# A change to a kernel

A Trainium2 kernel in raw Bass. Each change is traced through the code before it is run; then its result is given, and at the end why.

## The inputs

From the reference program:

~~~python
D_MODEL = 1024
BATCH = 1
SEQ = 512
DEPTH = 1
GRID_W = 64
CTX_LEN = 256
D_FF = 2816
MACARON_WEIGHT = 0.5
S5_WIDTH = 512
S5_GROUP = 16
S5_GROUPS = S5_WIDTH // S5_GROUP
S5_STATE = 64
GLA_HEADS = 4
GLA_DK = 64
GLA_DV = 128
GLA_KEY = GLA_HEADS * GLA_DK
GLA_VAL = GLA_HEADS * GLA_DV
GLA_GATE_RANK = 16
GLA_GATE_NORM = 16.0
GLA_CHUNK = 64
N_DIR = 2
N_BRANCH = 2
N_MOD = 9
RMS_EPS = 1e-6
D_IN = S5_WIDTH + 2 * GLA_KEY + 2 * GLA_VAL + N_DIR * GLA_GATE_RANK + N_BRANCH * D_MODEL
kernel_name = 'hybrid_s5_gla_macaron_dit_layer'
f32 = jnp.float32
~~~

The reference program's inputs, by name, type and shape:

~~~text
x: float32 [1, 512, 1024]
c: float32 [1, 1024]
ctx: float32 [1, 256, 1024]
c_ctx: float32 [1024]
ada_w: float32 [1, 1024, 9216]
ada_b: float32 [1, 9216]
ffn1_norm: float32 [1, 1024]
ffn1_w_gate: float32 [1, 1024, 2816]
ffn1_w_up: float32 [1, 1024, 2816]
ffn1_w_down: float32 [1, 2816, 1024]
mix_norm: float32 [1, 1024]
w_in: float32 [1, 1024, 4128]
s5_lambda_re: float32 [1, 2, 32, 64]
s5_lambda_im: float32 [1, 2, 32, 64]
s5_log_dt: float32 [1, 2, 32]
s5_b_re: float32 [1, 2, 32, 64, 16]
s5_b_im: float32 [1, 2, 32, 64, 16]
s5_c_re: float32 [1, 2, 32, 16, 64]
s5_c_im: float32 [1, 2, 32, 16, 64]
s5_d: float32 [1, 512]
s5_glu_w: float32 [1, 512, 512]
s5_glu_b: float32 [1, 512]
s5_out: float32 [1, 512, 1024]
gla_gate_up: float32 [1, 2, 16, 256]
gla_gate_b: float32 [1, 2, 256]
gla_norm: float32 [1, 512]
gla_out: float32 [1, 512, 1024]
w_o: float32 [1, 1024, 1024]
ffn2_norm: float32 [1, 1024]
ffn2_w_gate: float32 [1, 1024, 2816]
ffn2_w_up: float32 [1, 1024, 2816]
ffn2_w_down: float32 [1, 2816, 1024]
final_norm: float32 [1024]
~~~

## The kernel

This version passes the check below. Parts that the changes do not touch are left out, as marked.

~~~python
from contextlib import ExitStack
import math
import numpy as np
import concourse.bass as bass
from concourse import mybir
F32 = mybir.dt.float32
F32R = mybir.dt.float32r
I32 = mybir.dt.int32
ALU = mybir.AluOpType
ACT = mybir.ActivationFunctionType
AX = mybir.AxisListType
P = 128
D = 1024
KD = D // P
# ... lines 15 to 20 left out
NDIR = 2
DG = NDIR * G
# ... lines 23 to 37 left out
SLOTS = 4
# ... lines 39 to 71 left out
ADA_RING0, ADA_RING = 6, 2
ADA_EARLY = 4
# ... lines 74 to 76 left out
    return 2 if g < ADA_BOTH else 1
def ada_added(g, k):
    return sum(KD * ada_vecs(q) for q in range(ADA_START, g)) + k * ada_vecs(g)
def ada_acc0(g):
# ... lines 81 to 86 stand in the diff
    for name, count in parts:
        table[name] = n
        n += count
    table["end"] = n
_number(UNIT, [("ffn1", FFN_UNITS), ("q0", 1), ("q1", 1), ("glr", 1), ("k", 2), ("v", 4), ("u", 4), ("r", 4),
               ("gb", 8), ("ga", 8), ("mb", 4), ("glu", 2), ("ma", 4), ("wo", 8), ("ffn2", FFN_UNITS)])
GLA_ORDER = [("ket", 0, 1), ("sc", 0, 1), ("u", 1, 1), ("kv", 0, 2), ("u", 2, 1), ("z", 2, 1),
             ("ket", 1, 1), ("sc", 1, 1), ("u", 3, 1), ("kv", 1, 2), ("z", 3, 1), ("u", 4, 1), ("out", 1, 4),
             ("ket", 2, 1), ("sc", 2, 1), ("u", 5, 1), ("kv", 2, 2),
             ("ket", 3, 1), ("sc", 3, 1), ("u", 6, 1), ("kv", 3, 2), ("u", 7, 1), ("out", 3, 4)]
GLA_JOBS = sum(count for _, _, count in GLA_ORDER)
# ... lines 98 to 104 stand in the diff
              ("norm3", 1), ("out", 4)])
NADA = 9 * KD
GJ = {("z", 0): JOB["z0"], ("z", 1): JOB["z1"], ("u", 0): JOB["u0"]}
MJ = {key: JOB["merge"] + n for n, key in enumerate(MERGE_ORDER)}
# ... lines 109 to 149 left out
def build(nc, a, out):
# ... lines 151 to 157 left out
    def place(name, shape, dt, at=None):
        size = int(np.prod(shape[1:])) * 4
        off = top[0] if at is None else at
        t = nc.alloc_sbuf_tensor_at(name, shape, dt, offset=off)
        if at is None:
            top[0] += (size + 63) // 64 * 64
        assert off + size <= nc.sbuf_usable_end, (name, off + size)
        return t
    KB = 1024
    w_raw = place("w_raw", [P, SLOTS, 1024], F32)
    w_hi_at = top[0]
    w_hi = place("w_hi", [P, SLOTS, 1024], F32R)
    w_lo_at = top[0]
    w_lo = place("w_lo", [P, SLOTS, 1024], F32R)
    h_at = top[0]
# ... lines 173 to 175 left out
    x = place("x", [P, KD, NT], F32)
    ident = place("ident", [P, P], F32)
    ones = place("ones", [P, P], F32)
# ... lines 179 to 185 stand in the diff
    nsgn = place("nsgn", [P, 1], F32)
    lam8 = place("lam8", [P, 2, DG], F32)
    gn_in = place("gn_in", [4, P], F32)
# ... lines 189 to 193 left out
    scratch_at = top[0]
# ... lines 195 to 201 left out
    ada_at = (nc.sbuf_usable_end - 4 * (ADA_RING + 2) * D) // 64 * 64
# ... lines 203 to 258 left out
    gate_b = place("gate_b", [P, KD, NL], F32, at=h_at)
    mb = place("mb", [P, KD, NL], F32, at=h_at + 16 * KB)
    yb_hi = place("yb_hi", [P, 4, NL], F32R, at=h_at + 32 * KB)
    yb_lo = place("yb_lo", [P, 4, NL], F32R, at=h_at + 40 * KB)
    gate_a = place("gate_a", [P, KD, NL], F32, at=scratch_at)
    m_hi = place("m_hi", [P, KD, NL], F32R, at=scratch_at)
    m_lo = place("m_lo", [P, KD, NL], F32R, at=v_at + 8 * KB)
    x_in = place("x_in", [P, 6, D], F32, at=h_at)
    ada_w0 = place("ada_w0", [P, ADA_RING0, D], F32, at=h_at + 24 * KB)
    ada_hi = place("ada_hi", [P, ADA_EARLY, D], F32, at=w_hi_at)
    ada_lo = place("ada_lo", [P, ADA_EARLY, D], F32, at=w_lo_at)
# ... lines 270 to 281 stand in the diff
        s5p[0] += (int(np.prod(shape[1:])) * 4 + 63) // 64 * 64
        assert s5p[0] <= ada_at, name
        return t
# ... lines 285 to 289 left out
    powers = prep("powers", [P, 2, 9, DG])
    pr, pis = powers[:, 0, :, :], powers[:, 1, :, :]
    pw = prep("pw", [P, 2, 9, 4])
    coef = prep("coef", [P, 2, DG])
# ... lines 294 to 303 left out
    lam_in = place("lam_in", [DG, 2, P], F32, at=s5t_at + 4 * KB)
    out_sb = place("out_sb", [P, 4, D], F32, at=h_at)
    xg = place("xg", [P, KD, NL], F32, at=h_at + 16 * KB)
    ps = nc.alloc_psum_tensor("ps", [P, 8, 512], F32)
    def lat(j):
        return ps[:, 2 * (j % 4), :]
    def ctx_(j):
        return ps[:, 2 * (j % 4) + 1, :]
    def lam_p(c):
        return ps[:, 2 * c + 1, :].rearrange("p (k g) -> p k g", g=DG)
    def scan_part(c, shape):
        return ps[:, 5 + 2 * c, 0:int(np.prod(shape))].rearrange("p (k g) -> p k g", g=DG)
    def turned(c):
        return (lat, ctx_)[c % 2](MJ["yt", c // 2])
    def both(j, n):
# ... lines 319 to 324 stand in the diff
        return ctx_(j)[:, 0:2 * KD].rearrange("p (t v) -> p t v", v=2)
    ADA_COL = 384
    HALF = [slice(0, NL // 2), slice(NL // 2, NL)]
    def rows_half(h):
        return ctx_(JOB["ffn2"] + 2)[:, 2 * h:2 * h + 2]
    def ssq_half(c):
        return ctx_(JOB["ffn2"] + 3)[:, c]
    def rstd_half(h):
        return ctx_(JOB["ffn2"] + h)[:, 0:NL // 2]
    def ssq_lat():
        return ctx_(JOB["glr"])
    def ssq_ctx():
        return ctx_(JOB["glr"] + 1)[:, 0:NC]
# ... lines 338 to 341 left out
    def rstd_lat():
        return ctx_(JOB["q0"])
    def rstd_ctx():
        return ctx_(JOB["q1"])[:, 0:NC]
    with ExitStack() as es:
        def sem(name):
            return es.enter_context(nc.semaphore(name))
        job_done = sem("job_done")
        slot_read = [sem(f"slot_read{s}") for s in range(4)]
        w_here = [sem(f"w_here{s}") for s in range(4)]
        w_split = sem("w_split")
        hi_made = sem("hi_made")
        ada_here0 = [[sem(f"ada_first{g}_{k}") for k in range(KD)] for g in range(2)]
# ... lines 355 to 360 stand in the diff
        vec_in = sem("vec_in")
        s5_in = sem("s5_in")
        s5_own = sem("s5_own")
        s5_in_used = sem("s5_in_used")
        x_here = [sem(f"x_here{t}") for t in range(6)]
        ms_ok = sem("ms_ok")
        root_ok = sem("root_ok")
        root_inv = sem("root_inv")
        shift_ok = sem("shift_ok")
        silu_c = sem("silu_c")
        cols_ok = sem("cols_ok")
# ... lines 372 to 403 left out
        s5_act = sem("s5_act")
# ... lines 405 to 447 left out
        def wait_read(eng, j):
            if j >= 4:
                eng.wait_ge(slot_read[j % 4], j // 4)
        def was_read(eng, j):
            eng.wait_ge(slot_read[j % 4], j // 4 + 1)
        def is_done(eng, j):
            eng.wait_ge(job_done, j + 1)
        S5_LINKS = 4 + 12 + 2
        SMALL = 7
# ... lines 457 to 462 left out
        def _(sp):
            def unit(n, src, view):
                s = n % 4 if isinstance(n, int) else None
                sp.wait_ge(w_split, n + 1)
                sp.dma_start(view, src).then_inc(w_here[s], 16)
            def raw(s, k, c):
                return w_raw[:, s, 0:k * c].rearrange("p (k c) -> p k c", k=k)
            def ada_tile(g, k, first=False):
                s = k % ADA_RING
# ... lines 472 to 476 left out
            for t in range(2):
                sp.dma_start(x_in[:, 4 + t, :], a["ctx"][0, P * t:P * t + P, :]).then_inc(x_here[4 + t], 16)
            for k in range(KD):
# ... lines 480 to 488 stand in the diff
                for d in range(NDIR):
                    for q, name in enumerate(("s5_b_re", "s5_b_im")):
                        src = a[name][0, d, gs].rearrange("g p c -> p g c")
                        sp.dma_start(bm[64 * q:64 * q + 64, d, :, :], src).then_inc(s5_in, 16)
                        sp.dma_start(bms[64 - 64 * q:128 - 64 * q, d, :, :], src).then_inc(s5_in, 16)
                    for q, name in enumerate(("s5_c_re", "s5_c_im", "s5_c_re")):
                        sp.dma_start(c_in[:, d, q, :], a[name][0, d, gs].rearrange("g c p -> (g c) p"))\
                            .then_inc(s5_in, 16)
            def ffn(first, pre, parts, with_ada):
# ... lines 498 to 500 left out
                def seg(part, i):
# ... lines 502 to 507 left out
                    for v in range(2 * tiles):
# ... lines 509 to 512 left out
                        sp.dma_start(raw(s, KD, P), gu_src[v % 2][:, :, bass.ds(i * (SEG * P) + (f0 + v // 2) * P, P)])\
                            .then_inc(w_here[s], 16)
# ... lines 515 to 520 left out
                    for v in range(4):
# ... lines 522 to 526 left out
                        sp.dma_start(raw(s, tiles, 256), wd_src[:, bass.ds(i * SEG + f0, tiles), 256 * v:256 * v + 256])\
                            .then_inc(w_here[s], 16)
# ... lines 529 to 618 left out
        def _(pool):
            pool.sem_inc(w_split, 4)
# ... lines 621 to 627 left out
            def parts(s, cols, made):
# ... lines 629 to 631 left out
                pool.tensor_tensor(w_lo[:, s, 0:cols], w_raw[:, s, 0:cols], w_hi[:, s, 0:cols].bitcast(F32),
                                   ALU.subtract).then_inc(w_split, 1)
            def split(n, cols):
                pool.wait_ge(w_here[n % 4], 16 * (n // 4 + 1))
                is_done(pool, last_user(n - 4))
                parts(n % 4, cols, n + 1)
            def ffn(units, jobs, parts_, fresh):
                def seg(part, i):
                    js = Seg(jobs + part.jobs, part.tiles, part.side)
                    for v in range(part.useg):
# ... lines 642 to 648 stand in the diff
                                user = JOB["wo_b"] + v
                            pool.wait_ge(job_done, i * part.jseg + (user + 1))
                        pool.sem_inc(slot_taken, 1)
                        parts(n % 4, part.tiles * 256 if v >= 2 * part.tiles else 1024, i * part.useg + (n + 1))
# ... lines 653 to 675 left out
        def _(pe):
# ... lines 677 to 692 left out
            def transpose(o, i):
                return pe.transpose(o, i, ident[0:i.shape[0], 0:i.shape[0]])
            pe.wait_ge(consts, 8)
            pe.wait_ge(vec_in, 16 * 9)
            transpose(lat(JOB["vec"])[:, 0:P], vecs[:, :]).then_inc(job_done, 1)
            for k in range(KD):
                j = JOB["x"] + k
                wait_read(pe, j)
                for t in range(6):
                    if k == 0:
                        pe.wait_ge(x_here[t], 16)
                    last = transpose((lat, ctx_)[t // 3](j)[:, P * (t % 3):P * (t % 3) + P], x_in[:, t, P * k:P * k + P])
                last.then_inc(job_done, 1)
            def row_products(g):
# ... lines 707 to 716 stand in the diff
                wait_read(pe, j)
# ... lines 718 to 733 stand in the diff
            for t in range(6):
                o = lat(j)[:, P * t:P * t + P] if t < 4 else ctx_(j)[:, P * (t - 4):P * (t - 3)]
                last = pe.matmul(o, root[:, t:t + 1].to_broadcast([P, P]), ident[:, :], start=True, stop=True)
            last.then_inc(job_done, 1)
            pe.wait_ge(row_ok, 1)
# ... lines 739 to 745 stand in the diff
                if v % 2 == 0:
                    if v == 0:
                        pe.wait_ge(s5_in, i * (16 * 14) + 16 * 14)
                        for d in range(NDIR):
                            for q in range(2):
                                c = (2 * d + q) * P
                                transpose(ctx_(j)[:, c:c + P],
# ... lines 753 to 761 left out
                last.then_inc(job_done, 1)
# ... lines 763 to 768 left out
            def ada_job(g, j):
                pe.wait_ge(acc_ok, ada_added(g, KD))
                wait_read(pe, j)
                ada_sums(ada_cols(j), g).then_inc(job_done, 1)
            def row_sums(j, n):
# ... lines 774 to 778 left out
                last.then_inc(job_done, 1)
            def norm_sum(j, n):
# ... lines 781 to 786 left out
                last.then_inc(job_done, 1)
# ... lines 788 to 793 left out
            def spread(o, tiles, made):
# ... lines 795 to 810 left out
            def first_jobs(units, jobs):
                def part(v, k, c):
# ... lines 813 to 816 left out
                    if k == KD - 1 and c is HALF[1]:
                        last.then_inc(job_done, 1)
# ... lines 819 to 835 left out
            def ffn(units, jobs, parts, n, norms, act_base):
                two = n == NT
                def seg(part, i):
# ... lines 839 to 848 left out
                    for k in range(KD if joint else 0):
                        pe.wait_ge(h_ok, KD * norms + k + 1)
                        for v in range(joint):
# ... lines 852 to 857 left out
                            if k == KD - 1:
                                last.then_inc(job_done, 1)
                    for v in range(joint, 2 * tiles):
# ... lines 861 to 871 left out
                        for k in range(KD):
                            if v == 0 and part.segs == 0:
                                terms.append((h_ok, KD * norms + k + 1))
                            if two:
                                mv = [(h_hi[:, k, 384 * q:384 * q + 384], h_lo[:, k, 384 * q:384 * q + 384],
                                       (lat, ctx_)[q](j)[:, 0:384]) for q in range(2)]
                            else:
                                mv = [(h_hi[:, k, 0:NL], h_lo[:, k, 0:NL], lat(j))]
# ... lines 880 to 887 left out
                        last.then_inc(job_done, 1)
# ... lines 889 to 891 left out
                    def down_step(e, k):
# ... lines 893 to 906 left out
                        if k == tiles - 1:
                            last.then_inc(job_done, 1)
                    def lat_step(e, k):
# ... lines 910 to 920 left out
                        if k == tiles - 1:
                            last.then_inc(job_done, 1)
                    def ctx_step(e):
# ... lines 924 to 931 left out
                        last.then_inc(job_done, 1)
# ... lines 933 to 954 left out
            def tall_terms(name, q, j, toks, c=P):
# ... lines 956 to 958 left out
                for k in range(KD):
                    mv = [(h_hi[:, k, 0:NL], h_lo[:, k, 0:NL], lat(j)[0:c, :])]
# ... lines 961 to 964 left out
            def tall_job(name, q, j, toks, c=P):
                pe.wait_ge(w_split, UNIT[name] + q + 5)
                wait_read(pe, j)
                split_mm(tall_terms(name, q, j, toks, c)).then_inc(job_done, 1)
            def wide_job(name, j, cols, rows):
# ... lines 970 to 972 left out
                for k in range(KD):
# ... lines 974 to 976 left out
                    mv = [(w_hi[:, s, 512 * (k % 2):512 * (k % 2) + 512], w_lo[:, s, 512 * (k % 2):512 * (k % 2) + 512],
                           lat(j)[0:rows, :])]
                    terms.append((cols(h_hi, k), cols(h_lo, k), mv))
                split_mm(terms).then_inc(job_done, 1)
# ... lines 981 to 987 left out
            def contexts(name, q, j, c):
# ... lines 989 to 994 left out
                last.then_inc(job_done, 1)
# ... lines 996 to 1015 left out
            def gate_logits(p):
# ... lines 1017 to 1022 left out
                last.then_inc(job_done, 1)
            pe.wait_ge(small_in, 16 * (SMALL + 2))
# ... lines 1025 to 1032 left out
            for t in range(6):
# ... lines 1034 to 1037 left out
                last.then_inc(job_done, 1)
            for t in range(6):
                was_read(pe, JOB["vt"] + t)
            def turn_keys(p):
# ... lines 1042 to 1047 left out
                last.then_inc(job_done, 1)
            def scores(p):
# ... lines 1050 to 1056 left out
                last.then_inc(job_done, 1)
            def key_values(p):
# ... lines 1059 to 1061 left out
                for half in range(2):
# ... lines 1063 to 1073 left out
                    last.then_inc(job_done, 1)
            def readout(p):
                ti = p // 2
                pe.wait_ge(s_ok, p + 1)
                for t in range(4):
# ... lines 1079 to 1093 left out
                    last.then_inc(job_done, 1)
# ... lines 1095 to 1107 left out
            def turn_u(b, j):
# ... lines 1109 to 1115 left out
                last.then_inc(job_done, 1)
            def state_inputs(b, j):
# ... lines 1118 to 1128 left out
                last.then_inc(job_done, 1)
            def turn_o(c, j):
# ... lines 1131 to 1134 left out
                last.then_inc(job_done, 1)
# ... lines 1136 to 1148 left out
            def outputs(b):
# ... lines 1150 to 1160 left out
                last.then_inc(job_done, 1)
            def turn_y(p):
# ... lines 1163 to 1167 left out
                for c in (2 * p, 2 * p + 1):
                    for t in range(CH):
                        last = transpose(turned(c)[:, LCH * t:LCH * t + LCH], y_tok[:, t, P * c:P * c + P])
                    last.then_inc(*((turned_ok, 1) if c % 2 == 0 else (job_done, 1)))
            def out_product(name, i, j, yh, yl, ready=None):
# ... lines 1173 to 1182 left out
                split_mm(terms).then_inc(job_done, 1)
# ... lines 1184 to 1197 left out
            def out_job(q, j, c):
# ... lines 1199 to 1207 left out
                split_mm(terms).then_inc(job_done, 1)
# ... lines 1209 to 1224 left out
            for t in range(4):
# ... lines 1226 to 1231 left out
                last.then_inc(job_done, 1)
        @block.scalar
        def _(act):
            own = [0]
            def link(ins):
                own[0] += 1
                ins.then_inc(act_own, 1)
                act.wait_ge(act_own, own[0])
# ... lines 1240 to 1248 left out
            for q, name in enumerate(("s5_lambda_re", "s5_lambda_im")):
                for h in range(2):
                    act.dma_start(lam_in[:, q, SP5 * h:SP5 * h + SP5], a[name][0].rearrange("d g p -> (d g) p"))\
                        .then_inc(small_in, 16)
            act.dma_start(s5t[:, 0, :], a["s5_log_dt"][0].rearrange("d g -> (d g)").partition_broadcast(P))\
                .then_inc(small_in, 16)
            act.dma_start(gn_in[:, :], a["gla_norm"][0].rearrange("(r p) -> r p", p=P)).then_inc(small_in, 16)
            act.dma_start(dg5[:, :], a["s5_d"][0].rearrange("(g c) -> c g", c=GC),
                          allow_slow_non_contiguous=True).then_inc(small_in, 16)
            def row_squares(t):
                act.wait_ge(x_here[t], 16)
                act.activation(squares[:, t, :], x_in[:, t, :], ACT.Square, accum_out=root[:, t:t + 1]).then_inc(ms_ok, 1)
            for t in range(3):
                row_squares(t)
            j = JOB["vec"]
            is_done(act, j)
            act.activation(vt[:, :], lat(j)[:, 0:P], ACT.Copy).then_inc(slot_read[j % 4], 1)
            was_read(act, j)
# ... lines 1267 to 1285 stand in the diff
                act.activation(s5t[:, 9, :], s5t[:, 6, :], ACT.Sin).then_inc(s5_act, 1)
                link(act.activation(s5t[:, 10, :], s5t[:, 6, :], ACT.Abs))
                act.activation(s5t[:, 11, :], s5t[:, 10, :], ACT.Sin, bias=halfpi[:, :], scale=-1.0).then_inc(s5_act, 1)
            def s5_side(i, f, j):
                act.wait_ge(b_out, i * 64 + 16 * (f + 1))
                if f == 0:
                    cv = ctx_(j).rearrange("p (d q c) -> p d q c", d=NDIR, q=2)
                    for o, q, sg in ((cm, 0, nsgn), (cms, 1, sgn)):
                        act.activation(o[:, :, :, :].rearrange("p d g c -> p d (g c)"), cv[:, :, q, :], ACT.Copy,
                                       scale=sg[:, 0:1])
                act.activation(bt_sb[:, :, :].rearrange("p g c -> p (g c)"), lat(j), ACT.Copy)\
# ... lines 1297 to 1303 left out
            def norm(q, j, n):
# ... lines 1305 to 1318 left out
                act.wait_ge(cols_ok, q + 1)
# ... lines 1320 to 1327 left out
            def ffn(jobs, parts, n, act_base):
                def seg(part, i):
                    js = Seg(jobs + part.jobs, part.tiles, part.side)
                    g = ADA_START + part.segs + i
                    for f in range(part.tiles):
# ... lines 1333 to 1336 left out
                        act.wait_ge(job_done, (jg + 1) + i * part.jseg)
# ... lines 1338 to 1341 left out
                        if part.side:
                            j = js.side(2 * f)
                            act.wait_ge(job_done, (j + 1) + i * part.jseg)
# ... lines 1345 to 1350 left out
                        act.activation(dst, src, ACT.Copy).then_inc(act_hi_ok, 1)
# ... lines 1352 to 1362 left out
            act.wait_ge(xn_ok, KD)
            act.wait_ge(shift_ok, 1)
            for k in range(KD):
                for c, v in ((slice(0, NL), 0), (slice(NL, NT), 1)):
                    ins = act.activation(h_hi[:, k, c], scaled[:, k, c], ACT.Identity, bias=mod[:, k, v:v + 1])
                ins.then_inc(h_hi_ok, 1)
            act.activation(s5t[:, 1, :], s5t[:, 0, :], ACT.Exp).then_inc(s5_act, 1)
            ffn(JOB["ffn1"], PARTS1, NT, 0)
            act.activation(oms[:, 0:1], eps[:, :], ACT.Sqrt)
            for k in range(KD):
                was_read(act, JOB["norm1"] - 2 * KD + k)
                if k >= 2:
# ... lines 1375 to 1378 left out
            act.activation(root[:, 0:4], rows_lat(), ACT.Sqrt, bias=eps[:, :], scale=1.0 / D).then_inc(root_lat, 1)
# ... lines 1380 to 1384 left out
            act.wait_ge(cols_ok, 2)
# ... lines 1386 to 1394 left out
            act.activation(root[:, 4:6], rows_ctx(), ACT.Sqrt, bias=eps[:, :], scale=1.0 / D).then_inc(root_ctx, 1)
# ... lines 1396 to 1413 left out
            for d in range(2):
                act.dma_start(gate_up[RANK * d:RANK * d + RANK, d, :], a["gla_gate_up"][0, d]).then_inc(small_in, 16)
# ... lines 1416 to 1435 left out
            def take_v(t):
                j = JOB["vt"] + t
                is_done(act, j)
                act.activation(v_sb[:, t, :], lat(j), ACT.Copy).then_inc(slot_read[j % 4], 1)
# ... lines 1440 to 1450 left out
            def take_out(p):
                for t in range(4):
# ... lines 1453 to 1458 left out
                    act.sem_inc(o_ok, 1)
# ... lines 1460 to 1498 left out
            for name, b, j in CHUNK_JOBS:
# ... lines 1500 to 1502 left out
                if name == "ut":
                    act.activation(ut[:, 4 * b:4 * b + 4, :], lat(j)[:, 0:4 * NCH].rearrange("p (g c) -> p g c", g=4),
                                   ACT.Copy).then_inc(slot_read[j % 4], 1)
# ... lines 1506 to 1510 left out
                else:
# ... lines 1512 to 1517 left out
                    act.activation(xs[:, 0:nctx, dgs], ctxs, ACT.Copy).then_inc(slot_read[j % 4], 1)
# ... lines 1519 to 1522 left out
            for c in range(4):
                was_read(act, CJ["ybt", c])
                act.activation(yb_hi[:, c, :], r_sb[:, c, :], ACT.Copy).then_inc(ybh_ok, 1)
# ... lines 1526 to 1533 left out
            for c in range(4):
# ... lines 1535 to 1540 left out
                act.activation(token_order(y32[:, c, :]), src, ACT.Copy).then_inc(yh_ok, 1)
            def gated(c):
                act.wait_ge(ya_ok, c + 1)
                act.activation(ya_hi[:, c, :], lat(MJ["glu", c]), ACT.Copy).then_inc(yah_ok, 1)
            for c in range(4):
                j = MJ["glu", c]
                is_done(act, j)
                act.activation(lat(j), lat(j), ACT.Sigmoid, bias=vt[:, 120 + c:121 + c]).then_inc(glu_sig, 1)
# ... lines 1549 to 1551 left out
            for t in range(KD):
                act.wait_ge(m32_ok, t + 1)
                act.activation(m_hi[:, t, :], lat(JOB["ma"] + t), ACT.Copy).then_inc(mh_ok, 1)
# ... lines 1555 to 1578 left out
            act.wait_ge(cols_ok, 3)
# ... lines 1580 to 1593 left out
            for t in range(4):
                j = JOB["out"] + t
                is_done(act, j)
                act.activation(out_sb[:, t, 0:512], ctx_(j), ACT.Copy, scale=root[:, t:t + 1]).then_inc(out_low, 1)
        @block.vector
        def _(dve):
            own = [0]
            def link(ins):
                own[0] += 1
# ... lines 1603 to 1608 stand in the diff
            dve.memset(nsgn[64:128, :], -1.0).then_inc(consts, 1)
            dve.sem_inc(s5_in_used, 1)
            dve.sem_inc(b_out, 16)
            dve.sem_inc(k_out, 16)
            for q in range(2):
                dve.sem_inc(c_out[q], 16)
            f = [s5t[:, q, :] for q in range(16)]
            dt, lr, li, th = f[1], f[2], f[3], f[6]
            def s5_lambda():
                j = JOB["lam"]
                is_done(dve, j)
                dve.tensor_copy(li, lat(j)[:, DG:2 * DG])
                dve.tensor_copy(gn[:, :], lat(j)[:, P:P + 4])
                TS(lr, lat(j)[:, 0:DG], -1e-4, None, ALU.min).then_inc(slot_read[j % 4], 1)
# ... lines 1623 to 1691 left out
            def s5_b(i, h):
# ... lines 1693 to 1699 left out
                TT(bp[:, :, :, :], bp[:, :, :, :], tmp, ALU.add).then_inc(bp_ok, 1)
            def s5_c(i, h):
# ... lines 1702 to 1708 left out
                TT(o, o, ptmp[:, :, :, :], ALU.subtract).then_inc(bp_ok, 1)
            def s5_lags(i, h, j, read):
# ... lines 1711 to 1717 left out
                TT(kf[:, :, 7, :], src[:, :, 7, :], kf[:, :, 7, :], ALU.add).then_inc(slot_read[j % 4], 1)
# ... lines 1719 to 1722 left out
                TT(kf[:, :, 7, :], kf[:, :, 7, :], tmp, ALU.add).then_inc(k_ok, 1)
            def ada_add(g, k):
                s = k % ADA_RING
                tile = ada_w[:, s, :]
                dve.wait_ge(ada_here[s], (g - ADA_START) * (16 * KD // ADA_RING) + 16 * (k // ADA_RING + 1))
                for v in range(ada_vecs(g)):
                    acc = ada_vec(g, v)
                    if k == 0:
                        TS(acc, tile, cs[:, k, v:v + 1], None, ALU.mult).then_inc(acc_ok, 1)
                    else:
                        dve.wait_ge(acc_ok, ada_added(g, k - 1) + v + 1)
                        STT(acc, tile, cs[:, k, v:v + 1], acc, ALU.mult, ALU.add).then_inc(acc_ok, 1)
# ... lines 1735 to 1740 stand in the diff
                    vt[:, g_row:g_row + 8].unsqueeze(2).to_broadcast([P, 8, n]), ALU.add, ALU.mult).then_inc(cols_ok, 1)
            def add_square(q, k, n):
                q = q - 1
# ... lines 1744 to 1746 left out
                else:
                    dve.wait_ge(ssq_ok, KD * q + k)
                    TT(ssq[:, 0:n], ssq[:, 0:n], silu[:, k % 2, 0:n], ALU.add).then_inc(ssq_ok, 1)
# ... lines 1750 to 1756 left out
            def norm(q, n):
# ... lines 1758 to 1760 left out
                def xn(k):
# ... lines 1762 to 1766 left out
                    if k == KD - 1:
                        dve.wait_ge(xn_ok, KD * q + KD)
                        dve.sem_inc(slot_read[(j + 1) % 4], 1)
                dve.wait_ge(cols_ok, q + 1)
# ... lines 1771 to 1780 left out
            def ffn(jobs, parts, n, q, act_base):
                def seg(part, i):
# ... lines 1783 to 1786 left out
                    def done(j):
                        dve.wait_ge(job_done, (j + 1) + i * part.jseg)
# ... lines 1789 to 1793 left out
                    for f_ in range(tiles):
# ... lines 1795 to 1798 left out
                        if part.side:
                            if f_ == 0:
                                read(js.side(0))
                                dve.sem_inc(s5_in_used, 1)
# ... lines 1803 to 1816 left out
                        TT(lo, up, hi.bitcast(F32), ALU.subtract).then_inc(act_lo_ok, 1)
                        dve.wait_ge(act_lo_ok, i * SEG + (a0 + f_ + 1))
                        dve.sem_inc(slot_read[ju % 4], 1)
# ... lines 1820 to 1882 left out
            def square_sum(k, part, whole, sq, made, done):
# ... lines 1884 to 1886 left out
                else:
                    dve.wait_ge(done, k)
                    TT(part if k + 1 < KD else whole, part, sq, ALU.add).then_inc(done, 1)
# ... lines 1890 to 1897 left out
            def norm_mixer_head():
                dve.wait_ge(spread_done, 1)
                dve.wait_ge(cols_ok, 2)
                mixer_scaled(0)
                mixer_scaled(1)
            def norm_mixer():
                c = slice(0, NL)
                for k in range(KD):
# ... lines 1906 to 1911 left out
                    STT(h_lo[:, k, c], gu[:, k % 2, c], mod[:, 24 + k, 0:1], h_hi[:, k, c].bitcast(F32),
                        ALU.add, ALU.subtract).then_inc(h_ok, 1)
# ... lines 1914 to 1923 left out
                for k in range(KD):
# ... lines 1925 to 1928 left out
                    STT(h_lo[:, k, c], gu[:, k % 2, c], mod[:, 24 + k, 1:2], h_hi[:, k, c].bitcast(F32),
                        ALU.add, ALU.subtract).then_inc(hc_ok, 1)
            def scaled_tile(k, j):
                for c, v in ((slice(0, NL), 0), (slice(NL, NT), 1)):
                    rs = lat(j) if v == 0 else ctx_(j)[:, 0:NC]
                    ins = STT(scaled[:, k, c], x[:, k, c], amul[:, 0, k, v:v + 1], rs, ALU.mult, ALU.mult)
                ins.then_inc(xn_ok, 1)
            for k in range(KD):
# ... lines 1937 to 1949 stand in the diff
            dve.wait_ge(cols_ok, 1)
# ... lines 1951 to 1967 stand in the diff
                for c, v in ((slice(0, NL), 0), (slice(NL, NT), 1)):
# ... lines 1969 to 1974 stand in the diff
            ffn(JOB["ffn1"], PARTS1, NT, 0, 0)
            norm_mixer()
            def cumulate(p):
                ti, d = p // 2, p % 2
                j = GJ["z", p]
                gb_col = vt[:, 124 + 2 * d + ti:125 + 2 * d + ti]
                is_done(dve, j)
                dve.wait_ge(z_a, p + 1)
                link(TS(g_b[:, :].rearrange("p (b c) -> p b c", b=2), both(j, 384), gb_col, 0.0, ALU.add, ALU.min))
                dve.sem_inc(slot_read[j % 4], 1)
                link(TT(g_b[:, :], g_b[:, :], g_a[p % 2][:, :], ALU.subtract))
# ... lines 1986 to 1991 left out
                TT(g_d[:, :].rearrange("p (c t) -> p c t", t=LC), gv[:, :, last:last + 1].to_broadcast([P, 12, LC]),
                   gv, ALU.subtract).then_inc(z_d, 1)
# ... lines 1994 to 2008 left out
            def states(p):
# ... lines 2010 to 2013 left out
                for half in range(2):
# ... lines 2015 to 2034 left out
                    dve.sem_inc(slot_read[j % 4], 1)
                dve.sem_inc(s_ok, 1)
# ... lines 2037 to 2077 left out
            TT(ov, ov, oms[:, :].unsqueeze(2).to_broadcast([P, 16, DV]), ALU.mult).then_inc(ybtok_ok, 1)
# ... lines 2079 to 2088 left out
            def advance(cur, prev, k, shape):
# ... lines 2090 to 2102 left out
                TT(part(1, slice(*low)), rows(prev, high), rows(c_im, high), ALU.mult).then_inc(scan_step, 1)
                TT(part(1, slice(*high)), rows(prev, low), rows(c_im, low), ALU.mult).then_inc(scan_step, 1)
                dve.wait_ge(scan_step, n0 + 1)
                TT(cur, cur, part(0, every), ALU.add).then_inc(scan_step, 1)
                dve.wait_ge(scan_step, n0 + 4)
                TT(cur, cur, part(1, every), ALU.add).then_inc(scan_step, 1)
# ... lines 2109 to 2129 left out
            dve.tensor_copy(hb[:, :, :], xs[:, NC // CH - 1:NC // CH - 1 + LCH, G:DG][:, ::-1, :]).then_inc(states_ok, 1)
            def yb_low(c):
                dve.wait_ge(ybh_ok, c + 1)
                TT(yb_lo[:, c, :], r_sb[:, c, :], yb_hi[:, c, :].bitcast(F32), ALU.subtract).then_inc(yb_ok, 1)
# ... lines 2134 to 2142 left out
            for c in range(4):
                dve.wait_ge(yh_ok, c + 1)
                TT(y_lo[:, c, :].rearrange("p (k t) -> p t k", t=CH), turned(c).rearrange("p (t k) -> p t k", t=CH),
                   y_hi[:, c, :].bitcast(F32).rearrange("p (k t) -> p t k", t=CH), ALU.subtract).then_inc(yl_ok, 1)
                if c % 2:
                    dve.wait_ge(yl_ok, c + 1)
                    dve.sem_inc(slot_read[MJ["yt", c // 2] % 4], 1)
            for t in (5, 6):
                take_mb(t)
            def ya_low(c):
                j = MJ["glu", c]
                dve.wait_ge(yah_ok, c + 1)
                TT(ya_lo[:, c, :], lat(j), ya_hi[:, c, :].bitcast(F32), ALU.subtract).then_inc(slot_read[j % 4], 1)
# ... lines 2156 to 2164 left out
            def m_low(t):
                dve.wait_ge(mh_ok, t + 1)
                j = JOB["ma"] + t
                TT(m_lo[:, t, :], lat(j), m_hi[:, t, :].bitcast(F32), ALU.subtract).then_inc(m_ok, 1)
                dve.wait_ge(m_ok, t + 1)
                dve.sem_inc(slot_read[j % 4], 1)
            for t in range(KD):
# ... lines 2172 to 2178 left out
                TT(lat(j), lat(j), mb[:, t, :], ALU.add).then_inc(m32_ok, 1)
# ... lines 2180 to 2191 left out
            def sum_a(k):
# ... lines 2193 to 2196 left out
                else:
                    dve.wait_ge(ssq_ok, KD + k)
                    TT(ssq_half(c) if k + 1 < KD else ssq[:, c], ssq_half(c), silu[:, k % 2, c], ALU.add).then_inc(ssq_ok, 1)
            def sum_b(k):
# ... lines 2201 to 2206 left out
                TT(ssq_half(c) if k < 3 else ssq[:, c], ssq_half(c), silu[:, k % 2, c], ALU.add).then_inc(ssqb_ok, 1)
# ... lines 2208 to 2287 left out
~~~

## The check

Each version is built for the chip and then run in the instruction-level simulator with its race detector on. The run must end, and the outputs must be finite and agree with the reference within bounds. A version can fail by a data race, a semaphore race, a deadlock, NaN or inf, wrong values, a read of memory that it has not written, or a refusal by the build. The simulator fills memory that was never written with NaN and refuses most reads of bytes that still belong to an earlier tile. The race detector takes semaphore waits and drains, with what follows from them, as order. Queue order serves between TensorE's matmuls and transposes, except in the row-tile case below; on another engine it does not order a compute instruction's write after an earlier compute instruction's read, whatever the distance. It also counts as data races, when nothing orders them, two engines on one PSUM bank and 32-partition quadrant, reads included; two matmuls from different row tiles of one tiling mode into one bank and quadrant; and two Pool instructions in which different Q7 cores both read or both write the same 16 partitions, the cores being counted from each operand's start partition. A wait on an engine's compute instruction covers its earlier compute instructions. Most reads of SBUF or PSUM bytes last written under another tensor's name are refused, padding included.

## Change 1, to the kernel above

~~~diff
--- before.py
+++ after.py
@@ -81,6 +81,8 @@
     return 1 if g > ADA_MIX else 0
 def ada_summed(nth):
     return ADA_START if nth == 0 else None if nth == 1 else ADA_START + nth - 1
+STACKED = [(1, k) for k in range(2, 8)] + [(0, 0), (0, 1), (0, 2)]
+HI_RING = 6
 UNIT, JOB = {}, {}
 def _number(table, parts):
     n = 0
@@ -98,7 +100,7 @@
 MERGE_ORDER = [("y", 0), ("y", 1), ("y", 2), ("mb", 0), ("y", 3), ("mb", 1), ("y", 4), ("mb", 2), ("y", 5), ("mb", 3), ("y", 6),
                ("y", 7), ("mb", 4), ("yt", 0), ("yt", 1), ("mb", 5), ("mb", 6), ("glu", 0), ("glu", 1), ("glu", 2), ("glu", 3),
                ("mb", 7)]
-_number(JOB, [("vec", 1), ("x", KD), ("row1", 1), ("lam", 1), ("spread", 1), ("col1", 1), ("row0", 1), ("col0", 1), ("skip", 1),
+_number(JOB, [("vec", 1), ("x", KD), ("row1", 1), ("spread", 1), ("col1", 1), ("row0", 1), ("col0", 1), ("lam", 1), ("skip", 1),
               ("ffn1", FFN1_JOBS), ("norm1", 0), ("q0", 1), ("q1", 1), ("glr", 1), ("k", 2), ("z0", 1), ("z1", 1),
               ("v", 4), ("u0", 1), ("vt", 6), ("gla", GLA_JOBS), ("chunks", 32), ("gb", 8), ("ga", 8), ("merge", len(MERGE_ORDER)),
               ("ma", KD), ("wo", KD), ("ada7", 1), ("wo_b", 4), ("ffn2", FFN2_JOBS),
@@ -179,7 +181,8 @@
     vt = place("vt", [P, P], F32)
     mod = place("mod", [P, NADA, 2], F32)
     amul = place("amul", [P, 3, KD, 2], F32)
-    cs = place("cs", [P, KD, 2], F32)
+    cs = place("cs", [P, KD, 4], F32)
+    cs_parts = place("cs_parts", [P, KD, 4], F32R)
     eps = place("eps", [P, 1], F32)
     halfpi = place("halfpi", [P, 1], F32)
     sgn = place("sgn", [P, 1], F32)
@@ -270,12 +273,19 @@
     ada_last = place("ada_last", [P, KD - ADA_RING0, D], F32, at=scratch_at + 24 * KB)
     squares = place("squares", [P, 6, D], F32, at=scratch_at)
     scaled = place("scaled", [P, KD, NT], F32, at=scratch_at)
-    ada_row = place("ada_row", [2, 2, D], F32, at=ada_at + 4 * ADA_RING * D)
+    ada_row = place("ada_row", [4, 2, D], F32, at=ada_at + 4 * ADA_RING * D)
+    tile_hi = place("tile_hi", [P, HI_RING, D], F32R, at=h_at)
+    ada_w0_low = place("ada_w0_low", [P, ADA_RING0, D], F32R, at=h_at + 24 * KB)
+    ada_last_low = place("ada_last_low", [P, KD - ADA_RING0, D], F32R, at=scratch_at + 24 * KB)
     assert scratch_at + 32 * KB <= s5_at
     def first_tile(g, k):
         if g:
             return (ada_hi, ada_lo)[k // ADA_EARLY][:, k % ADA_EARLY, :]
         return ada_w0[:, k, :] if k < ADA_RING0 else ada_last[:, k - ADA_RING0, :]
+    def first_low(g, k):
+        if g:
+            return (w_hi, w_lo)[k // ADA_EARLY][:, k % ADA_EARLY, :]
+        return ada_w0_low[:, k, :] if k < ADA_RING0 else ada_last_low[:, k - ADA_RING0, :]
     s5p = [s5_at]
     def prep(name, shape):
         t = place(name, shape, F32, at=s5p[0])
@@ -319,6 +329,8 @@
         return ps[:, 2 * (j % 4):2 * (j % 4) + 2, 0:n]
     def ada_cols(j, c0=0):
         return lat(j)[:, c0:c0 + 2 * KD].rearrange("p (t v) -> p t v", v=2)
+    def ada_quads(j):
+        return lat(j)[:, 0:4 * KD].rearrange("p (t v) -> p t v", v=4)
     def ada_vec(g, v):
         return ada_acc[:, v + ada_acc0(g), :]
     def ada_late(j):
@@ -355,6 +367,12 @@
         ada_here = [sem(f"ada_here{s}") for s in range(ADA_RING)]
         row_ok = sem("row_ok")
         row_half_ok = sem("row_half_ok")
+        cs_hi_ok = sem("cs_hi_ok")
+        cs_lo_ok = sem("cs_lo_ok")
+        cs_zero = sem("cs_zero")
+        tile_used = sem("tile_used")
+        tile_hi_ok = sem("tile_hi_ok")
+        tile_lo_ok = sem("tile_lo_ok")
         acc_ok = sem("acc_ok")
         consts = sem("consts")
         small_in = sem("small_in")
@@ -480,9 +498,9 @@
                 sp.dma_start(first_tile(1, k), ada_src(1, k)).then_inc(ada_here0[1][k], 16)
             first_src = [a[w][0].rearrange("(k p) c -> p k c", p=P) for w in ("ffn1_w_gate", "ffn1_w_up")]
             for n in range(2):
-                sp.dma_start(raw(n, KD, P), first_src[n][:, :, 0:P]).then_inc(w_here[n], 16)
                 for k in range(4 * n, 4 * n + 4):
                     sp.dma_start(first_tile(0, k), ada_src(0, k)).then_inc(ada_here0[0][k], 16)
+                sp.dma_start(raw(n, KD, P), first_src[n][:, :, 0:P]).then_inc(w_here[n], 16)
             def s5_batch(i):
                 sp.wait_ge(s5_in_used, i + 1)
                 gs = bass.ds(i * 8, 8)
@@ -642,7 +660,7 @@
                         n = units + part.units + v
                         pool.wait_ge(w_here[n % 4], i * (4 * part.useg) + 16 * (n // 4 + 1))
                         if fresh and n < 4:
-                            is_done(pool, JOB["row1"])
+                            pool.wait_ge(cols_ok, 1)
                         else:
                             user = js.gu(v - 4) if v >= 4 else js.jobs - KD + 2 * v + 1
                             if not fresh and part.segs + i == 0 and v < 4:
@@ -707,10 +725,20 @@
                 j = JOB[f"row{g}"]
                 wait_read(pe, j)
                 for k in range(KD):
-                    pe.wait_ge(ada_here0[g][k], 16)
-                    for q in range(2):
-                        last = pe.matmul((lat, ctx_)[q](j)[0:2, :], cs[:, k, :], first_tile(g, k)[:, 512 * q:512 * q + 512],
-                                         start=(k == 0), stop=(k == KD - 1))
+                    if (g, k) in STACKED:
+                        n = STACKED.index((g, k))
+                        pe.wait_ge(cs_lo_ok, 1)
+                        pe.wait_ge(tile_lo_ok, n + 1)
+                        passes = [(cs_parts, tile_hi[:, n % HI_RING, :]), (cs_parts, first_low(g, k))]
+                    else:
+                        pe.wait_ge(ada_here0[g][k], 16)
+                        passes = [(cs, first_tile(g, k))]
+                    for r, (st, mv) in enumerate(passes):
+                        if r:
+                            last.then_inc(tile_used, 1)
+                        for q in range(2):
+                            last = pe.matmul((lat, ctx_)[q](j)[0:4, :], st[:, k, :], mv[:, 512 * q:512 * q + 512],
+                                             start=(k == 0 and r == 0), stop=(k == KD - 1 and r == len(passes) - 1))
                 last.then_inc(job_done, 1)
             def turn_row(g, count):
                 j = JOB[f"col{g}"]
@@ -718,16 +746,11 @@
                 for t in range(KD):
                     if g == 0 and t == KD // 2:
                         pe.wait_ge(row_half_ok, 1)
-                    last = transpose(ada_cols(j)[:, t, :], ada_row[:, g, P * t:P * t + P])
+                    last = transpose(ada_quads(j)[:, t, :], ada_row[:, g, P * t:P * t + P])
                 last.then_inc(job_done, count)
             pe.wait_ge(silu_c, 1)
+            pe.wait_ge(cs_zero, 1)
             row_products(1)
-            j = JOB["lam"]
-            pe.wait_ge(small_in, 16 * SMALL)
-            wait_read(pe, j)
-            transpose(lat(j)[:, 0:DG], lam_in[:, 0, :])
-            transpose(lat(j)[:, P:P + 4], gn_in[:, :])
-            transpose(lat(j)[:, DG:2 * DG], lam_in[:, 1, :]).then_inc(job_done, 1)
             j = JOB["spread"]
             wait_read(pe, j)
             pe.wait_ge(root_inv, 1)
@@ -739,7 +762,13 @@
             turn_row(1, 1)
             row_products(0)
             pe.wait_ge(row_ok, 2)
-            turn_row(0, 2)
+            turn_row(0, 1)
+            j = JOB["lam"]
+            pe.wait_ge(small_in, 16 * SMALL)
+            wait_read(pe, j)
+            transpose(lat(j)[:, 0:DG], lam_in[:, 0, :])
+            transpose(lat(j)[:, P:P + 4], gn_in[:, :])
+            transpose(lat(j)[:, DG:2 * DG], lam_in[:, 1, :]).then_inc(job_done, 2)
             def s5_side(i, v, j):
                 h = v // 2
                 pe.wait_ge(bp_ok, i * 8 + (v + 1))
@@ -1267,19 +1296,33 @@
             for v, row in enumerate((104, 112)):
                 ins = act.activation(cs[:, :, v], vt[:, row:row + 8], ACT.Silu)
             ins.then_inc(silu_c, 1)
+            act.wait_ge(silu_c, 1)
+            act.activation(cs_parts[:, :, 0:2], cs[:, :, 0:2], ACT.Copy).then_inc(cs_hi_ok, 1)
             for t in range(3, 6):
                 row_squares(t)
             act.wait_ge(ms_ok, 6)
             act.activation(root[:, :], root[:, :], ACT.Sqrt, bias=eps[:, :], scale=1.0 / D).then_inc(root_ok, 1)
+            def round_tile(n):
+                g, k = STACKED[n]
+                act.wait_ge(ada_here0[g][k], 16)
+                if n >= HI_RING:
+                    act.wait_ge(tile_used, n - HI_RING + 1)
+                act.activation(tile_hi[:, n % HI_RING, :], first_tile(g, k), ACT.Copy).then_inc(tile_hi_ok, 1)
+            is_done(act, JOB["x"] + KD - 1)
+            act.wait_ge(ms_ok, 6)
+            for n in range(HI_RING):
+                round_tile(n)
             j = JOB["row1"]
             is_done(act, j)
-            act.activation(ada_row[:, 1, :].rearrange("p (b c) -> p b c", b=2), both(j, 512)[0:2], ACT.Copy)\
+            act.activation(ada_row[:, 1, :].rearrange("p (b c) -> p b c", b=2), both(j, 512)[0:4], ACT.Copy)\
                 .then_inc(slot_read[j % 4], 1)
             was_read(act, j)
             act.sem_inc(row_ok, 1)
+            for n in range(HI_RING, len(STACKED)):
+                round_tile(n)
             j = JOB["row0"]
             is_done(act, j)
-            act.activation(ada_row[:, 0, 0:512], lat(j)[0:2, :], ACT.Copy).then_inc(row_ok, 1)
+            act.activation(ada_row[:, 0, 0:512], lat(j)[0:4, :], ACT.Copy).then_inc(row_ok, 1)
             def s5_trig():
                 act.wait_ge(s5_dve, 1)
                 act.activation(s5t[:, 8, :], s5t[:, 4, :], ACT.Exp).then_inc(s5_act, 1)
@@ -1603,6 +1646,7 @@
                 ins.then_inc(dve_own, 1)
                 dve.wait_ge(dve_own, own[0])
             TT, TS, STT = dve.tensor_tensor, dve.tensor_scalar, dve.scalar_tensor_tensor
+            dve.memset(cs[:, :, 2:4], 0.0).then_inc(cs_zero, 1)
             dve.memset(sgn[0:64, :], -1.0).then_inc(consts, 1)
             dve.memset(sgn[64:128, :], 1.0).then_inc(consts, 1)
             dve.memset(nsgn[0:64, :], 1.0).then_inc(consts, 1)
@@ -1735,6 +1779,10 @@
             def ada_bias(cols, g):
                 t, n = slice(KD * g, KD * g + KD), ada_vecs(g)
                 return TT(mod[:, t, 0:n], cols[:, :, 0:n], vt[:, t].unsqueeze(2).to_broadcast([P, KD, n]), ALU.add)
+            def quad_bias(quads, g):
+                t = slice(KD * g, KD * g + KD)
+                link(TT(mod[:, t, :], quads[:, :, 0:2], vt[:, t].unsqueeze(2).to_broadcast([P, KD, 2]), ALU.add))
+                link(TT(mod[:, t, :], mod[:, t, :], quads[:, :, 2:4], ALU.add))
             def scale_cols(q, g_row):
                 n = ada_vecs(3 * q + 1)
                 STT(amul[:, q, :, 0:n], mod[:, 24 * q + 8:24 * q + 16, 0:n], 1.0,
@@ -1937,13 +1985,21 @@
                 j = JOB["x"] + k
                 is_done(dve, j)
                 dve.tensor_copy(x[:, k, :].rearrange("p (b c) -> p b c", b=2), both(j, 384)).then_inc(slot_read[j % 4], 1)
+            dve.wait_ge(cs_hi_ok, 1)
+            TT(cs_parts[:, :, 2:4], cs[:, :, 0:2], cs_parts[:, :, 0:2].bitcast(F32), ALU.subtract).then_inc(cs_lo_ok, 1)
             dve.wait_ge(root_ok, 1)
             dve.reciprocal(root[:, :], root[:, :]).then_inc(root_inv, 1)
-            s5_lambda()
+            def low_tile(n):
+                g, k = STACKED[n]
+                dve.wait_ge(tile_hi_ok, n + 1)
+                TT(first_low(g, k), first_tile(g, k), tile_hi[:, n % HI_RING, :].bitcast(F32),
+                   ALU.subtract).then_inc(tile_lo_ok, 1)
+            for n in range(len(STACKED)):
+                low_tile(n)
             j = JOB["col1"]
             is_done(dve, j)
-            link(ada_bias(ada_cols(j), 1))
-            dve.sem_inc(slot_read[j % 4], 1)
+            quad_bias(ada_quads(j), 1)
+            dve.sem_inc(slot_read[j % 4], 2)
             scale_cols(0, 72)
             for k in range(KD - 4, KD):
                 was_read(dve, JOB["x"] + k)
@@ -1951,17 +2007,17 @@
             for k in range(KD):
                 scaled_tile(k, JOB["spread"])
             dve.wait_ge(xn_ok, KD)
-            dve.sem_inc(slot_read[JOB["spread"] % 4], 2)
+            dve.sem_inc(slot_read[JOB["spread"] % 4], 1)
             j = JOB["row0"]
             is_done(dve, j)
-            dve.tensor_copy(ada_row[:, 0, 512:D], ctx_(j)[0:2, :]).then_inc(row_half_ok, 1)
+            dve.tensor_copy(ada_row[:, 0, 512:D], ctx_(j)[0:4, :]).then_inc(row_half_ok, 1)
             dve.wait_ge(row_half_ok, 1)
             dve.wait_ge(row_ok, 2)
             dve.sem_inc(slot_read[j % 4], 1)
             j = JOB["col0"]
             is_done(dve, j)
-            ada_bias(ada_cols(j), 0).then_inc(shift_ok, 1)
-            dve.wait_ge(shift_ok, 1)
+            quad_bias(ada_quads(j), 0)
+            dve.sem_inc(shift_ok, 1)
             dve.sem_inc(slot_read[j % 4], 1)
             for k in range(KD):
                 dve.wait_ge(h_hi_ok, k + 1)
@@ -1969,6 +2025,8 @@
                     ins = STT(h_lo[:, k, c], scaled[:, k, c], mod[:, k, v:v + 1], h_hi[:, k, c].bitcast(F32),
                               ALU.add, ALU.subtract)
                 ins.then_inc(h_ok, 1)
+                if k == 3:
+                    s5_lambda()
             for k in range(5):
                 ada_add(ADA_START, k)
             s5_angle()
~~~

### Trace

1. Hunks in the diff's order.
 - `STACKED` lists nine (g, k) pairs: (1,2) to (1,7), then (0,0) to (0,2). `HI_RING` is 6.
 - JOB order: "lam" moves from after row1 to after col0.
 - `cs` grows to [P,KD,4]; `cs_parts` (F32R) is new.
 - `ada_row` gets 4 partitions; `tile_hi`, `ada_w0_low` and `ada_last_low` are aliases; `first_low` and `ada_quads` are new.
 - Six semaphores are added.
 - SP issues the raw weights after the ada tiles.
 - Pool's fresh wait becomes `cols_ok` 1.
 - PE: split row products, four-row turns, later lam.
 - ACT: `cs_parts` high half, `round_tile`, four-row copies.
 - DVE: `cs` memset, low half, `low_tile`, `quad_bias`, moved releases and moved `s5_lambda`.

2. Job numbers. vec is 0, x is 1 to 8, row1 9. Then spread 10, col1 11, row0 12, col0 13, lam 14, skip 15, ffn1 from 16. Slots j%4: row1 1, spread 2, col1 3, row0 0, col0 1, lam 2, skip 3. Does `job_done` still match? `turn_row(0, 1)` brings it to 14, and lam's `then_inc(job_done, 2)` to 16, covering lam and skip. `is_done(dve, JOB["lam"])` asks for 15 and is met only by that increment. The count holds.

3. Slot releases. After x, the slots stand at 3, 2, 2, 2 (slot 0 includes vec).
 - row1 needs slot 1 at 2, spread slot 2 at 2, col1 slot 3 at 2, row0 slot 0 at 3: all present.
 - col0 needs slot 1 at 3, from ACT's row1 copy. lam needs slot 2 at 3, from the spread `sem_inc` of 1.
 - Jobs 16 to 19 need 4 each: row0, col0, lam's TS, and col1's `sem_inc(..., 2)`, which also stands for skip.
 Every count agrees.

4. `cs`. DVE zeroes `cs[:, :, 2:4]`; ACT writes columns 0 and 1, which are different words. PE waits `silu_c` and `cs_zero`. ACT waits on its own `silu_c` before reading `cs` for `cs_parts`. DVE waits `cs_hi_ok`, writes columns 2:4 and raises `cs_lo_ok`, on which PE waits before a stacked pass. All four columns are written under the name PE reads.

5. Does `tile_hi` overwrite `x_in` too early? Both occupy 24 KB from `h_at`. ACT waits for the last x job, so PE's transposes are finished, and for `ms_ok` 6, which covers its own square reads. No other printed reader of `x_in` exists. `ada_w0` starts at +24 KB, just past `tile_hi`.

6. The in-place low tile. For (1,2), `first_tile` is `ada_hi[:, 2]` at `w_hi_at`, and `first_low` is `w_hi[:, 2]` at the same bytes. The subtraction reads and writes element for element, both SBUF inputs start at partition 0, and no second tile overlaps it. ACT has read the raw tile before `tile_hi_ok`, and DVE waits n+1. The DMA is ordered through ACT's wait on `ada_here0`. PE reads the result as `w_hi`, its last writing name. (1,7) gives `w_lo[:, 3]`; (0,2) gives `ada_w0_low[:, 2]`. Unstacked (1,0), (1,1) and (0,3) to (0,7) are still read under the original names.

7. Ring reuse. n=6 goes to slot 0 after `tile_used` 1; n=8 to slot 2 after 3. PE attaches `tile_used` to the second matmul of the high pass; the Trainium skill's TensorE page says matmuls complete in program order, so the first is finished too. DVE's read of `tile_hi` precedes `tile_lo_ok`, which PE awaited before that pass. Both readers are therefore ordered before ACT's rewrite.

8. Start and stop flags. g=1 begins with k=0, one fp32 pass, start true; k=7 stops only at r=1. g=0 begins with stacked k=0, start at r=0 only, and stops at k=7 with one pass. The q groups lie in different banks, so per the skill's PSUM page no clear touches the other. fp32 and fp32r passes add into fp32 PSUM, and each matmul pairs equal dtypes. Columns 0:2 hold the high part times the whole tile, 2:4 the low part; for an unstacked tile columns 2:4 add zero. Their sum is the product wanted.

9. Turning and bias. `ada_row[:, g, 128t:128t+128]` is [4,128], transposed with a 4x4 identity to [P,4]; eight fill 32 columns. `quad_bias` adds 0:2 and the bias, then 2:4; each TT has one PSUM input, and `link` orders the two. `shift_ok` and the slot releases follow the second link.

10. Could the engines lock? ACT rounds n=0..5 before it waits for row1, and row1 needs exactly `tile_lo_ok` 6. DVE raises `root_inv` before `low_tile`, so spread does not wait on later tiles. After row1, ACT frees `row_ok`, then rounds 6 to 8; `tile_used` 3 is already past. DVE finishes 6 to 8 without needing col1, then takes col1, scaled tiles and row0. PE's lam waits for spread's release, which DVE gives before row0. `s5_lambda` at k=3 waits for lam, which PE issues before ffn1; ACT's `h_hi` needs only `xn_ok` and `shift_ok`. No cycle appears.

11. Pool now waits `cols_ok` 1 before overwriting `w_hi`/`w_lo`. DVE raises it after col1, which PE issues after row1, so all row1 reads and all low writes there have finished. col1 needs nothing from Pool behind that wait. `h_hi` and `h_lo` overwrite `tile_hi` and `ada_w0` only after `shift_ok` or col0, behind row0's matmuls.

12. Does the later `s5_lambda` leave `s5_angle` reading unfenced `li`, `lr`? `ada_add(ADA_START, 1)` waits for `acc_ok` from the k=0 add, a later DVE instruction, which covers the lambda writes. `lam_in` sits at `s5t_at + 4 * KB`; the printed early writers do not overlap it. PSUM bank 4 is protected for job 18 by slot 2 reaching 4, if the left-out lines of `ffn` wait for it.

13. Space: `cs` and `cs_parts` add 192 bytes. The total cannot be formed, and the omitted top is not printed.

14. Nothing printed remains open. The riskiest new access is ACT's rewrite of the `tile_hi` ring, closed by `act.wait_ge(tile_used, n - HI_RING + 1)`; next is the in-place low tile, closed by `dve.wait_ge(tile_hi_ok, n + 1)`. The forecast is a pass, with residual risk in the omitted `first_jobs` lines and the mixed fp32/fp32r accumulation.

Verdict before the run: it passes the check (chance of passing: 80 in 100).

### Result

The version failed with a data race.

~~~text
RaceCondition: Single-core race (core 0)
READ(s5t_158) without proper synchronization with prior op WRITE(s5t_158) that updates small_in to 80, but this READ only waited on small_in >= 0. The prior op is SDMA packets on HWDGE queue of Activation (qActDynamicHW) engines 0,1,2,3,4,5,6,7,8,9,10,11,12,13,14,15 (#13 on engine 0).
Prior Instruction I-10139 : ACT DMACopy out=[dt.float32@s5t_158_set:[[1024, 128], [1, 64]]] in=[dt.float32@in_s5_log_dt_dram_set:[[0, 128], [1, 64]]] queue=qActDynamicHW mode=Copy oob_is_err=True cce_op=AluOpType.bypass single_packet=False ant_dge_precooked=True  update:S[small_in]+=16
Current Instruction I-10210 : ACT Activation out=[dt.float32@s5t_158_set+64:[[1024, 128], [1, 64]]] in=[dt.float32@s5t_158_set:[[1024, 128], [1, 64]], 0, 1, 0] func=ActivationFunctionType.Exp  update:S[s5_act]++1
~~~

## Trying a fix

ACT's `Exp` reads `s5t[:, 0, :]` while nothing orders it after ACT's own `s5_log_dt` DMA, the fifth of its `small_in` transfers (5 x 16 = 80); the message credits the read with `small_in` 0. Before the change PE waited `16 * SMALL` for lam, DVE waited for lam in `s5_lambda()`, and only afterwards came `shift_ok`, on which ACT waits before `Exp`. Moving lam behind `turn_row(0, 1)`, and `s5_lambda()` into the `h_lo` loop, removed `small_in` from everything behind `shift_ok`. ACT needs its own wait before `Exp`. The full 112 counts all seven early transfers; 80 could be filled partly by later ones. Moving lam back would undo the intended order. PE's lam and DVE's `s5_lambda()` keep their order.

~~~diff
--- before.py
+++ after.py
@@ -1410,4 +1410,5 @@
                     ins = act.activation(h_hi[:, k, c], scaled[:, k, c], ACT.Identity, bias=mod[:, k, v:v + 1])
                 ins.then_inc(h_hi_ok, 1)
+            act.wait_ge(small_in, 16 * SMALL)
             act.activation(s5t[:, 1, :], s5t[:, 0, :], ACT.Exp).then_inc(s5_act, 1)
             ffn(JOB["ffn1"], PARTS1, NT, 0)
~~~

The wait puts all seven transfers before `Exp`. It cannot lock: ACT issues them earlier, and none waits for `Exp`. The two `gate_up` transfers that also raise `small_in` are issued later on ACT, so they are ordered after the wait and cannot race with its count. No slot or job count moves and no space is added. The remaining risk is a second order once carried by lam in left-out lines, likely among early tenants near `lam_in`. Chance of passing: 85 in 100.

The patched version passed the check.

The run confirms that `act.wait_ge(small_in, 16 * SMALL)` removes the race and that the build, order and values hold in the simulator; the patched version was not run on a chip. The patch cures the fault: ACT now has a real order before the read. Because the semaphore is shared, that read also waits for `lam_in`, `gn_in` and `dg5`, which it does not use. Nothing of the change is given up, and the printed code shows no second place to mend.

## Why change 1 failed

Issuing a DMA from ACT does not order ACT's later reads after it: the Trainium skill's DMA page says that completion is known only from the full semaphore increment. Before the change, `is_done` on `row0` already gave ACT that order, since PE ran lam first. A chip has the same missing order and could read a stale log step; the DMA is issued much earlier, so a wrong value is possible rather than certain.

The trace in hindsight. Step 12 stopped short. It asked whether the later `s5_lambda` leaves `s5_angle` unfenced, and looked at `li`, `lr` and `lam_in`, but never listed who else relied on the moved `pe.wait_ge(small_in, 16 * SMALL)`. Step 10 followed that PE block only for deadlock. No step visited the `Exp` line, which the change leaves as it was.

The printed code shows it: the load of `s5t[:, 0, :]` carries `.then_inc(small_in, 16)`, and of the printed ACT waits up to the `Exp`, on `row0`, `xn_ok` and `shift_ok` among others, none follows lam after the move. Step 14's "Nothing printed remains open" was therefore false.

The slot, `job_done` and `tile_used` counts of steps 2, 3 and 7 hold on recount. The residual risk named in step 14, `first_jobs` and the mixed fp32 and fp32r accumulation, was not what failed, and the patched version passed with both untouched.

To carry over. When a block holding a semaphore wait moves later on one engine, list every buffer that the semaphore guards and check each later access to it, on any engine and in unchanged lines too, for an order that came only through the old position.
